# A change to a kernel

A Trainium2 kernel in raw Bass. Each change is traced through the code before it is run; then its result is given, and at the end why.

## The inputs

From the reference program:

~~~python
D_MODEL = 1024
BATCH = 1
SEQ = 512
DEPTH = 2
N_A = DEPTH // 2
N_B = DEPTH - N_A
POOL_WINDOWS = (2, 4, 8, 16)
N_POOL_GROUPS = len(POOL_WINDOWS)
GROUP_CH = D_MODEL // N_POOL_GROUPS
HEAD_DIM = 64
N_Q_HEADS = D_MODEL // HEAD_DIM
N_KV_HEADS = 4
Q_PER_KV = N_Q_HEADS // N_KV_HEADS
WINDOW = 128
BLOCK = 128
ROPE_THETA = 10000.0
ATTN_SCALE = 1.0 / math.sqrt(HEAD_DIM)
NEG_INF = -1e30
D_FF = 2816
CONV_WIDTH = 3
RMS_EPS = 1e-6
DEPTH_2 = 1
PLE_DIM = 256
M_HEADS = 4
M_HEAD_DIM = 128
M_WIDTH = M_HEADS * M_HEAD_DIM
M_CHUNK = 64
A_HEADS = 8
A_KV_GROUPS = 2
A_HEAD_DIM = 64
A_WIDTH = A_HEADS * A_HEAD_DIM
KV_WIDTH = A_KV_GROUPS * A_HEAD_DIM
CMP_BLOCK = 32
CMP_STRIDE = 16
CMP_HIDDEN = 128
SEL_BLOCK = 64
N_SELECT = 16
WINDOW_2 = 512
A_Q_BLOCK = 32
ALIBI_MAX = 8.0
MIX_WIDTH = M_WIDTH + A_WIDTH
IN_WIDTH = 4 * M_WIDTH + 2 * M_HEADS + A_WIDTH + 6 * KV_WIDTH + 3 * A_HEADS
D_FF_2 = 2048
EPS = 1e-6
NEG = -1e30
BIG = 1e30
_drawn_inputs = setup_inputs
def setup_inputs(seed=0):
    out = dict(first_inputs(seed))
    for name, value in second_inputs(seed + 1).items():
        if name != "x":
            out[name + "_2"] = value
    return out
def setup_inputs(seed=0):
    import zlib
    import numpy as np
    out = dict(_drawn_inputs(seed))
    spreads = {}
    factors = {'ffn_conv_b': 3.301,
     'ln1_g_2': 3.012,
     'mlstm_norm_g_2': 6.759,
     'cmp_pos_k_2': 8.0,
     'cmp_pos_v_2': 27.941,
     'cmp_k_w1_2': 3.596,
     'cmp_k_w2_2': 3.654,
     'ln2_g_2': 3.13,
     'conv_b_2': 8.0,
     'ple_norm_g_2': 64.0}
    for name, (base, spread) in spreads.items():
        noise = np.random.default_rng([zlib.crc32(name.encode()), seed]).standard_normal(out[name].shape)
        drawn = base * np.exp(spread * noise) if base else spread * noise
        out[name] = __import__('jax').numpy.asarray(drawn.astype(out[name].dtype))
    for name, factor in factors.items():
        out[name] = (out[name] * factor).astype(out[name].dtype)
    return out
~~~

## The kernel

This version passes the check below. Parts that the changes do not touch are left out, as marked.

~~~python
import math
from contextlib import ExitStack
import numpy as np
import concourse.bass as bass
from concourse import mybir
ALU = mybir.AluOpType
ACT = mybir.ActivationFunctionType
F32 = mybir.dt.float32
F32R = mybir.dt.float32r
I32 = mybir.dt.int32
U32 = mybir.dt.uint32
AX = mybir.AxisListType.X
P = 128
S = 512
D = 1024
KD = 8
# ... lines 17 to 43 left out
def build(nc, A, out):
    with ExitStack() as ctx:
# ... lines 46 to 60 left out
        M = at("M", [P, KD, S], m_at)
# ... lines 62 to 183 left out
        s_sq, s_sum = sem("x_squared"), sem("squares_added")
# ... lines 185 to 321 left out
                                            AHEAD[border][1] - 8 + 2 * (at_ - NSPL) + 1]
                        before = None
                else:
                    split_in[m] = spls[at_]
                if before is not None:
                    had_by[m] = before
                held = [new for new, grow in AHEAD if new - HELD <= m < new and new != first["o"]]
                free_at[at_] = (held[0] if held else m + 1, m)
        BEFORE = {1: 3, 2: first["out0"] - 1, 3: first["o"] - 1, 4: first["in1"] - 1, 5: first["out1"] - 1,
                  6: first["wo2"] - 1, 7: first["in2"] - 1, 8: first["out2"] - 1}
        EXCHANGED = {15: (0,), 27: (1,), 30: (2,), 36: (3, 4)}
        def load(e, n):
            if n >= NRAW:
                e.wait_ge(s_lo, n - NRAW + 1)
            src, width, _ = pieces[n]
            dst = raws[n % NRAW][:, 0:width]
            if len(src.shape) == 3:
                dst = dst.rearrange("p (k c) -> p k c", k=src.shape[1])
            e.dma_start(dst, src).then_inc(s_raw[n % NRAW], 16)
        def high_ahead(e, n):
            for m in due[n]:
                split_high(e, m)
        def low_ahead(e, n):
            for m in due[n]:
                split_low(e, m)
        def split_high(e, n):
            src, width, gain = pieces[n]
            e.wait_ge(s_raw[n % NRAW], 16 * (n // NRAW + 1))
            if n in had_by:
                e.wait_ge(*used[had_by[n]])
            elif n in more_free:
                e.wait_ge(*more_free[n])
            e.activation(split_in[n][0][:, 0:width], raws[n % NRAW][:, 0:width], ACT.Copy,
                         scale=1.0 if gain is None else gain).then_inc(s_hi, 1)
        def split_low(e, n):
            src, width, gain = pieces[n]
            wh, wl = split_in[n]
            raw = raws[n % NRAW][:, 0:width]
            e.wait_ge(s_hi, n + 1)
            if first["z"] <= n < first["z"] + 8:
                e.tensor_tensor(wh[:, GATE_C + 32:GATE_C + 64], raw[:, GATE_C:GATE_C + 32],
                                wh[:, GATE_C:GATE_C + 32].bitcast(F32), ALU.subtract)
            if gain is None:
                e.tensor_tensor(wl[:, 0:width], raw, wh[:, 0:width].bitcast(F32), ALU.subtract).then_inc(s_lo, 1)
            else:
                e.scalar_tensor_tensor(wl[:, 0:width], raw, gain, wh[:, 0:width].bitcast(F32), ALU.mult,
                                       ALU.subtract).then_inc(s_lo, 1)
        GATE_C, GATE_ROWS = 384, 96
        def multiply_gates(e, b, n, xh, xl, start, stop):
            w = split_in[n][0][:, GATE_C - 32:GATE_C + 64]
            e.matmul(b, w, xh, start=start, stop=False, skip_group_check=True)
            return e.matmul(b, w, xl, start=False, stop=stop, skip_group_check=True)
        def multiply(e, n, outs, xh, xl, k, nk, closing=False, joined=False, late=(), part=None):
            wh, wl = split_in[n]
            e.wait_ge(s_lo, n + 1)
            o = 2 * P if part == 1 else 0
            for i, b in enumerate(outs):
                w = b.shape[0]
                if i >= len(outs) - len(late):
                    e.wait_ge(*late[i - len(outs)])
                if w == GATE_ROWS:
                    m = multiply_gates(e, b, n, xh, xl, k == 0, k == nk - 1)
                else:
                    e.matmul(b, wh[:, o:o + w], xh, start=k == 0, stop=False, skip_group_check=joined)
                    e.matmul(b, wh[:, o:o + w], xl, start=False, stop=False, skip_group_check=joined)
                    m = e.matmul(b, wl[:, o:o + w], xh, start=False, stop=k == (nk - HELD - 1 if closing else nk - 1),
                                 skip_group_check=joined)
                if k == nk - 1:
                    m.then_inc(s_acc, 1)
                elif i == len(outs) - 1 and part != 0:
                    m.then_inc(s_used, 1)
                o += w
        LATE = 3
        def multiply_late(e, n, outs, j, k):
            e.wait_ge(s_lo, n + 1)
            o = 0
            for i, b in enumerate(outs[:-1]):
                w = b.shape[0]
                h, l = (x[:, o:o + w] for x in split_in[n])
                e.matmul(b, h, Hh[:, k, :], start=k == 0, stop=False)
# ... lines 402 to 408 stand in the diff
                for i in range(LATE):
                    w = outs[-1].shape[0]
                    h, l = (x[:, o:o + w] for x in split_in[n - k + i])
                    e.matmul(outs[-1], h, Hh[:, i, :], start=i == 0, stop=False)
                    e.matmul(outs[-1], h, Hl[:, i, :], start=False, stop=False)
                    e.matmul(outs[-1], l, Hh[:, i, :], start=False, stop=False).then_inc(s_used, 1)
        def multiply_half(e, b, h, l, xh, xl, half, start, stop):
            c = slice(256 * half, 256 * half + 256)
            e.matmul(b[:, c], h, xh[:, c], start=start, stop=False, skip_group_check=True)
            e.matmul(b[:, c], h, xl[:, c], start=False, stop=False, skip_group_check=True)
            return e.matmul(b[:, c], l, xh[:, c], start=False, stop=stop, skip_group_check=True)
        def turn_squares(e, bank, sq):
            for b in range(4):
                m = e.transpose(bank[:, b * P:(b + 1) * P], sq[:, b * P:(b + 1) * P], ident[:, :])
            m.then_inc(s_stat, 1)
        def variance(e, k, bank):
            e.wait_ge(s_stat, CHAIN_AT[k])
            e.tensor_reduce(st[:, 0:4], bank[:, :].rearrange("p (b c) -> p b c", b=4), AX, ALU.add).then_inc(s_var, 1)
        def root(e, k):
            e.wait_ge(s_var, CHAIN_AT[k])
            e.tensor_tensor(st[:, 4:8], st[:, 0:4], st[:, 128:132], ALU.pow).then_inc(s_rs, 1)
        def spread(e, k, bank):
            e.wait_ge(s_rs, CHAIN_AT[k])
            for b in range(4):
                m = e.matmul(bank[:, b * P:(b + 1) * P], st[:, 4 + b:5 + b].to_broadcast([P, P]), ident[:, :],
                             start=b == 0, stop=True, skip_group_check=True, is_transpose=True)
            m.then_inc(s_spread, 1)
        def keep_root(e, k, bank):
            e.wait_ge(s_spread, SPREAD_AT[k])
            e.activation(RB[:, :], bank[:, :], ACT.Copy).then_inc(s_rb, 1)
        def half_bank(q, half):
            return Q_BANKS[q][POST_BANK + half]
        def half_square(e, q, half, sq, begin, end):
            bank, o = half_bank(q, half), 256 * half
            for b in range(2):
                m = e.matmul(bank[:, o + b:o + b + 1], sq[:, (2 * half + b) * P:(2 * half + b + 1) * P], mean[:, 0:1],
                             start=begin and b == 0, stop=True, skip_group_check=True)
            if end:
                m.then_inc(s_stat, 1)
        def turn_half(e, q, half, part, sq):
            bank = half_bank(q, half)
            for b in range(2):
                m = e.transpose(bank[:, (2 * b + part) * P:(2 * b + part + 1) * P],
                                sq[:, (2 * half + b) * P:(2 * half + b + 1) * P], ident[:, :])
            if part:
                m.then_inc(s_stat, 1)
        def half_sum(e, q, half):
            e.wait_ge(s_stat, CHAIN_AT[POST_CHAIN[q]] - 1 + half)
            e.tensor_reduce(st[:, 2 * half:2 * half + 2], half_bank(q, half)[:, :].rearrange("p (b c) -> p b c", b=2), AX,
                            ALU.add).then_inc(s_var, 1)
        def half_variance(e, q, half):
            e.wait_ge(s_stat, CHAIN_AT[POST_CHAIN[q]] - 1 + half)
            o = 2 * half
            e.tensor_scalar(st[:, o:o + 2], half_bank(q, half)[:, 256 * half:256 * half + 2], EPS, None,
                            ALU.add).then_inc(s_var, 1)
        def half_root(e, q, half):
            e.wait_ge(s_var, CHAIN_AT[POST_CHAIN[q]] - 1 + half)
            o = 2 * half
            e.tensor_tensor(st[:, 4 + o:6 + o], st[:, o:o + 2], st[:, 128:130], ALU.pow).then_inc(s_rs, 1)
        def half_spread(e, q, half):
            e.wait_ge(s_rs, CHAIN_AT[POST_CHAIN[q]] - 1 + half)
            bank, o = half_bank(q, half), 256 - 256 * half
            for b in range(2):
                m = e.matmul(bank[:, o + b * P:o + (b + 1) * P], st[:, 4 + 2 * half + b:5 + 2 * half + b].to_broadcast([P, P]),
                             ident[:, :], start=b == 0, stop=True, skip_group_check=True, is_transpose=True)
            m.then_inc(s_spread, 1)
        def spread_roots(q):
            i = POST_BANK if q < 2 else POST_BANK - 4
            return psum[:, i:i + 2, :].rearrange("p b c -> p (b c)")[:, 256:768]
        EARLY = {4: 3, 5: 4}
        RHS = ((1, 1, "ffn_pre0"), (2, 2, None), (3, 4, "ffn_pre1"), (4, 5, "ln1"), (5, 7, "ln2"), (6, 8, "ple_g"))
        PRE_CHAIN = (2, 4, 6, 8, 9, 10)
        STAT_BANK = 7
        J_BANKS = (banks, banks, turned, turned, turned, turned)
        Q_BANKS = (banks, banks, turned, turned)
        L_BANKS = (banks, turned, turned)
        def rhs_high(e, j, c, half=None):
            v, f, gain = RHS[j]
            if f == 4:
                e.wait_ge(*used[first["o"] + 8 + (3 if c < 4 else 7)])
            elif f == 7 and c < EARLY[4]:
                e.wait_ge(*used[first["wo2"] + 8 + c])
            elif c == 0:
                e.wait_ge(*used[BEFORE[f]])
            e.wait_ge(*x_at(v, c, 1 if half is None else half))
            t = slice(0, S) if half is None else slice(256 * half, 256 * half + 256)
            e.activation(Hh[:, c, t], X[:, c, t], ACT.Copy,
                         scale=1.0 if gain is None else col(gain, c)).then_inc(s_hh, 1)
        def rhs_low(e, j, c, half=None):
            v, f, gain = RHS[j]
            e.wait_ge(s_hh, rhs_at(f, c, 1 if half is None else half))
            t = slice(0, S) if half is None else slice(256 * half, 256 * half + 256)
            e.scalar_tensor_tensor(Hl[:, c, t], X[:, c, t], 1.0 if gain is None else col(gain, c),
                                   Hh[:, c, t].bitcast(F32), ALU.mult, ALU.subtract).then_inc(s_hl, 1)
        def rhs_square(e, j, c):
            v, f, gain = RHS[j]
# ... lines 505 to 516 stand in the diff
                    e.wait_ge(s_gsum, (c + 1) // 2)
                else:
                    e.wait_ge(s_sq, 8 * j + c + 1)
                if c != order[0]:
                    e.wait_ge(s_sum, sum_at(j, order.index(c)))
                if c == order[0]:
                    e.scalar_tensor_tensor(M[:, 0, :], M[:, 0, :], EPS / P, M[:, c, :], ALU.add, ALU.add).then_inc(s_sum, 1)
                else:
                    e.tensor_tensor(M[:, 0, :], M[:, 0, :], M[:, c, :], ALU.add).then_inc(s_sum, 1)
        def gpsimd_sums(e):
            for c in (1, 3):
                e.wait_ge(s_sq, c + 2)
                e.tensor_tensor(M[:, c, :], M[:, c, :], M[:, c + 1, :], ALU.add).then_inc(s_gsum, 1)
        def act_rhs(e, j, k):
            if j < 4:
                if k == 0:
                    for half in range(2):
                        for c in range(3):
                            if half or c > (0 if j == 0 else 1):
                                rhs_high(e, j, c, half)
                            if half == 0 and c == 0:
                                for i in range(1 if j == 0 else 3, 4):
                                    act_take(e, j, i)
                            if j == 0 and 0 < 3 * half + c < 5:
                                split_high(e, 5 + 3 * half + c)
                    rhs_square(e, j, 0)
                elif k < 6:
                    rhs_high(e, j, k + 2)
                    rhs_square(e, j, k)
                    if k == 5:
                        rhs_square(e, j, 6)
                        rhs_square(e, j, 7)
                return
            for c in range(EARLY[j], 4) if k == 0 else range(k + 3, min(k + 4, KD)):
                rhs_high(e, j, c)
            for c in range(2) if k == 0 else range(k + 1, min(k + 2, KD)):
                rhs_square(e, j, c)
        def pe_first_group(e, j, name, nk, outs, free):
            f = RHS[j][1]
            bank = J_BANKS[j][STAT_BANK]
            halved = 3 if j < 4 else 0
            for half in range(2):
                for k in range(halved):
                    n = first[name] + k
                    e.wait_ge(s_hl, rhs_at(f, k, half))
                    if half == 0:
                        e.wait_ge(s_lo, n + 1)
                    wh, wl = split_in[n]
                    o = 0
                    for i, b in enumerate(outs):
                        w = b.shape[0]
                        if k == 0 and half == 0:
                            e.wait_ge(*free[i])
                        if w == GATE_ROWS:
                            c = slice(256 * half, 256 * half + 256)
                            m = multiply_gates(e, b[:, c], n, Hh[:, k, c], Hl[:, k, c], k == 0 and half == 0, False)
                        else:
                            m = multiply_half(e, b, wh[:, o:o + w], wl[:, o:o + w], Hh[:, k, :], Hl[:, k, :], half,
                                              k == 0 and half == 0, False)
                        o += w
                        if half == 0 and (k, i) == ((0, 3) if j == 0 else (1, 2)):
                            half_spread(e, j, 1)
                        if j > 0 and k == 0 and half == 0 and i == 0:
                            e.wait_ge(s_qsum, added_at(j + 1, 0, 0))
                            turn_half(e, j, 1, 0, T[5])
                        if j > 0 and k == 0 and half == 0 and i == 1:
                            e.wait_ge(s_psq, tile_at(j, 7, 1))
                            turn_half(e, j, 1, 1, T[POST_T[j][7]])
                    if half:
                        m.then_inc(s_used, 1)
            for k in range(halved, nk):
# ... lines 588 to 594 stand in the diff
                    spread(e, PRE_CHAIN[j], bank)
        POST_GAIN = ("mix_post0", "ffn_post0", "mix_post1", "ffn_post1")
        POST_CHAIN = (1, 3, 5, 7)
        POST_BANK = 4
        POST_T = ((5, 6, 7, 0, 1, 2, 3, 4),) + ((5, 6, 7, 0, 0, 1, 2, 6),) * 3
        def post_gain(q, c):
            return pgain[:, c:c + 1] if q == 0 else col(POST_GAIN[q], c)
        def post_square(e, q, c, bank, done, scale=ROOT_D):
            e.wait_ge(*done)
            if q == 1 and c == 3:
                e.wait_ge(s_sin, 2)
            e.activation(T[POST_T[q][c]], bank[:, :], ACT.Square, scale=scale).then_inc(s_psq, 1)
        def post_take(e, q, c, bank):
            e.wait_ge(s_psq, tile_at(q, c))
            e.tensor_scalar(M[:, c, :], bank[:, :], post_gain(q, c), None, ALU.mult).then_inc(s_pev, 1)
        def post_pair(e, q, c):
            a, b = T[POST_T[q][c]], T[POST_T[q][c + 1]]
            e.tensor_tensor(a, a, b, ALU.add).then_inc(s_pair, 1)
        def post_merge(e, q, c, d, pair, count):
            a, b = T[POST_T[q][c]], T[POST_T[q][d]]
            e.wait_ge(s_pair, pairs_at(q) + pair)
            if count > 1:
                e.wait_ge(s_merge, count - 1)
            e.tensor_tensor(a, a, b, ALU.add).then_inc(s_merge, 1)
        def pe_close(e, q, name, xh, xl, nk):
            n = first[name] + 2 * nk - HELD
            for half in range(2):
                for i in range(4):
                    bank = Q_BANKS[q][i]
                    if half:
                        e.wait_ge(s_pev, taken_at(q, 4 + i))
                    for k in range(HELD):
                        if half == 0 and i == 0:
                            e.wait_ge(s_lo, n + k + 1)
                        h, l = (x[:, i * P:(i + 1) * P] for x in split_in[n + k])
                        m = multiply_half(e, bank, h, l, xh[:, nk - HELD + k, :], xl[:, nk - HELD + k, :], half, False, k == HELD - 1)
                        if k == HELD - 1:
                            m.then_inc(s_acc, 1)
                        if k == 1 and half and i == 0:
                            e.wait_ge(s_qsum, added_at(q, 1, 0))
                            turn_half(e, q, 0, 0, T[5])
                            e.wait_ge(s_psq, tile_at(q, 7, 0))
                            turn_half(e, q, 0, 1, T[POST_T[q][7]])
                        if k == 3 and half and i == 1:
                            half_spread(e, q, 0)
        def act_close(e, q, name):
            for half in range(2):
                for i in range(4):
                    if half and i > 1:
                        rhs_high(e, q, i - 2, 0)
                    e.wait_ge(s_acc, acc_base[name, 1] + 4 * half + i + 1)
                    if half == 0 and i == 0:
                        e.wait_ge(s_pair, pairs_at(q) + 2)
                    c = slice(256 * half, 256 * half + 256)
                    e.activation(T[POST_T[q][4 + i]][:, c], Q_BANKS[q][i][:, c], ACT.Square,
                                 scale=ROOT_D).then_inc(s_psq, 1)
                    if half and i < 3:
                        act_take(e, q, i)
        def half_take(e, q, i):
            e.wait_ge(s_psq, tile_at(q, 4 + i, 0))
            e.tensor_scalar(M[:, 4 + i, 0:256], Q_BANKS[q][i][:, 0:256], post_gain(q, 4 + i), None,
                            ALU.mult).then_inc(s_pev, 1)
        def act_take(e, q, i):
            e.activation(M[:, 4 + i, 256:512], Q_BANKS[q][i][:, 256:512], ACT.Copy,
                         scale=post_gain(q, 4 + i)).then_inc(s_pea, 1)
        def added_at(q, half, i):
            return 2 * half + i if q == 0 else 6 * q - 2 + 3 * half + i
        def add_square(e, q, i, half):
            n = added_at(q, half, i)
            c = slice(256 * half, 256 * half + 256)
            e.wait_ge(s_merge, MERGES[q])
            e.wait_ge(s_psq, tile_at(q, 4 + i, half))
            if n > 0:
                e.wait_ge(s_qsum, n)
            if q > 0 and i == 0:
                e.scalar_tensor_tensor(T[5][:, c], T[5][:, c], EPS / P, T[POST_T[q][4 + i]][:, c], ALU.add,
                                       ALU.add).then_inc(s_qsum, 1)
            else:
                e.tensor_tensor(T[5][:, c], T[5][:, c], T[POST_T[q][4 + i]][:, c], ALU.add).then_inc(s_qsum, 1)
        def dve_close(e, q):
# ... lines 675 to 684 left out
        def scale_m(e, q, c, half=None):
# ... lines 686 to 692 left out
            e.tensor_tensor(M[:, c, t], M[:, c, t], spread_roots(q)[:, t], ALU.mult).then_inc(s_psc, 1)
        def add_m_dve(e, q, c, half=None):
            e.wait_ge(s_psc, scaled_at(q, c, 1 if half is None else half))
            t = slice(0, S) if half is None else slice(256 * half, 256 * half + 256)
            e.tensor_tensor(X[:, c, t], X[:, c, t], M[:, c, t], ALU.add).then_inc(s_xd, 1)
# ... lines 698 to 736 left out
        def sp_load(e):
# ... lines 738 to 741 left out
            for n in range(4):
                e.dma_start(M[:, 2 * n:2 * n + 2, :].rearrange("p a c -> p (a c)"),
# ... lines 744 to 770 left out
        def act_pool_mixer(e):
# ... lines 772 to 776 left out
            for n in (0, 2):
                e.wait_ge(s_xt[n], 16)
                e.activation(xsq[n][:, :, :], M[:, 2 * n:2 * n + 2, :], ACT.Square,
# ... lines 780 to 788 left out
            for half in range(2):
# ... lines 790 to 796 left out
                if half == 0:
                    for n in (2, 3):
                        e.activation(M[:, n, :], banks[4 + n][:, :], ACT.Copy, scale=pgain[:, n:n + 1]).then_inc(s_pea, 1)
# ... lines 800 to 803 left out
        def dve_pool_mixer(e):
# ... lines 805 to 812 left out
            for half in range(2):
                n = 2 * half + 1
                e.wait_ge(s_xt[n], 16)
                e.tensor_tensor_reduce(xsq[n][:, :, :], M[:, 2 * n:2 * n + 2, :], M[:, 2 * n:2 * n + 2, :], 1.0, 0.0,
# ... lines 817 to 1004 left out
        def act_ffn(e, l):
            j, q, G, nt = FFN_J[l], FFN_Q[l], NG[l], NTILE[l]
            n0 = first[f"in{l}"]
            for g in range(G):
                for k in range(8):
# ... lines 1010 to 1012 left out
                    if 8 * g + k == (8 if l < 2 else 7):
                        keep_root(e, PRE_CHAIN[j], J_BANKS[j][STAT_BANK])
# ... lines 1015 to 1032 left out
        def dve_ffn(e, l):
            j, q, G, nt = FFN_J[l], FFN_Q[l], NG[l], NTILE[l]
            n0 = first[f"in{l}"]
            for g in range(G):
                if g > 1 or g and l == 2:
                    dve_take(e, l, g - 1)
                for k in range(8):
# ... lines 1040 to 1043 left out
                    if l < 2 and g == 1 and k == 0:
                        variance(e, PRE_CHAIN[j], J_BANKS[j][STAT_BANK])
# ... lines 1046 to 1079 left out
        def dve_summed_rhs(e, j, k):
# ... lines 1081 to 1083 left out
            if k == 7:
                variance(e, PRE_CHAIN[j], J_BANKS[j][STAT_BANK])
# ... lines 1086 to 1151 left out
        def exchange(e, t):
# ... lines 1153 to 1158 left out
            for r in range(4):
                e.dma_start(to[32 * r:32 * r + 32, :, :],
                            M[32 * (r ^ 1):32 * (r ^ 1) + 32, m0:m0 + 2, :]).then_inc(s_swap[t % 2], 16)
        def parted(u):
            return u + 1 - (u // 4 + 1)
        def act_turn_copy(e, t):
            name, g, tile, b0, m0 = TURN[t]
            for i in range(2):
# ... lines 1167 to 1171 left out
                e.activation(M[:, m0 + i, :], banks[b0 + i][:, :], ACT.Copy).then_inc(s_tq, 1)
        def dve_cosine(e, t):
# ... lines 1174 to 1180 left out
            for i in range(2):
# ... lines 1182 to 1184 left out
                e.scalar_tensor_tensor(T[COSINE_T[(2 * t + i) % 4]], M[:, m0 + i, :], scale, T[3], ALU.mult,
# ... lines 1186 to 1348 left out
        def act_window(e):
            for what, *i in WIN:
                if what in WIN_PIECE and i[1:] != [0 if what == "o1" else 1]:
# ... lines 1352 to 1358 left out
                    if what == "q0" and k == 0:
                        keep_root(e, PRE_CHAIN[1], banks[STAT_BANK])
# ... lines 1361 to 1377 left out
        def dve_window(e):
            for what, *i in WIN:
                if what in WIN_PIECE and i[1:] != [0 if what == "o1" else 1]:
# ... lines 1381 to 1383 left out
                    if what == "q0" and k == 0:
                        variance(e, PRE_CHAIN[1], J_BANKS[1][STAT_BANK])
# ... lines 1386 to 2017 left out
        def act_second(e):
            for what, *i in MIX:
                if what in MIX_PIECE and i[1:] != [0]:
# ... lines 2021 to 2032 left out
                    if what == "z0" and k == 7:
                        e.wait_ge(s_sum, sum_at(3, 7))
                        load_w1(e, 0, s_w1)
                    if what == "z1" and k == 0:
                        keep_root(e, PRE_CHAIN[3], J_BANKS[3][STAT_BANK])
# ... lines 2038 to 2076 left out
        def dve_second(e):
            step = 0
            for what, *i in MIX:
                if what in MIX_PIECE and i[1:] != [0]:
# ... lines 2081 to 2083 left out
                    if what == "z1" and k == 0:
                        variance(e, PRE_CHAIN[3], J_BANKS[3][STAT_BANK])
# ... lines 2086 to 2236 left out
        FT_SQ = [T[4], T[5], T[6], T[7], M[:, 0, :], M[:, 1, :], M[:, 2, :], M[:, 3, :]]
        def act_ple(e):
# ... lines 2239 to 2246 left out
            keep_root(e, PRE_CHAIN[5], turned[STAT_BANK])
# ... lines 2248 to 2547 left out
~~~

## The check

Each version is built for the chip and then run in the instruction-level simulator with its race detector on. The run must end, and the outputs must be finite and agree with the reference within bounds. A version can fail by a data race, a semaphore race, a deadlock, NaN or inf, wrong values, a read of memory that it has not written, or a refusal by the build. The simulator fills memory that was never written with NaN and refuses most reads of bytes that still belong to an earlier tile.

## Change 1, to the kernel above

~~~diff
--- before.py
+++ after.py
@@ -402,7 +402,10 @@
                 e.matmul(b, h, Hl[:, k, :], start=False, stop=False)
                 e.matmul(b, l, Hh[:, k, :], start=False, stop=False)
                 o += w
-                if k == 1 and i == 1:
+                if j == 3 and k == 0 and i == 1:
+                    e.wait_ge(s_sum, sum_at(j, 7))
+                    turn_squares(e, J_BANKS[j][STAT_BANK], M[:, 0, :])
+                if (k, i) == ((2, 0) if j == 3 else (1, 1)):
                     spread(e, PRE_CHAIN[j], J_BANKS[j][STAT_BANK])
             if k == LATE - 1:
                 e.wait_ge(s_rb, j + 1)
@@ -505,12 +508,13 @@
             e.wait_ge(*x_at(v, c))
             e.activation(M[:, c, :], X[:, c, :], ACT.Square, scale=ROOT_D).then_inc(s_sq, 1)
         SUM_BEFORE = {2: (1,), 3: (2, 3), 4: (4,), 5: (5, 6, 7)}
+        SUM_BEFORE_Z = {5: (1, 2, 3, 4, 5, 6, 7)}
         SUM_BEFORE_LATE = {2: (1, 2), 3: (3,), 4: (4,), 5: (5,), 6: (6, 7)}
         SUM_BEFORE_FIRST = {4: (1,), 5: (5, 3, 6, 7)}
         def sum_at(j, n):
             return 7 * j + n - (2 if j else 0)
         def dve_sums(e, j, k):
-            table = SUM_BEFORE_FIRST if j == 0 else SUM_BEFORE if j < 4 else SUM_BEFORE_LATE
+            table = (SUM_BEFORE_FIRST, SUM_BEFORE, SUM_BEFORE, SUM_BEFORE_Z, SUM_BEFORE_LATE, SUM_BEFORE_LATE)[j]
             order = [c for i in sorted(table) for c in table[i]]
             for c in table.get(k, ()):
                 if j == 0 and c < 5:
@@ -588,7 +592,7 @@
                 e.wait_ge(s_hl, rhs_at(f, k))
                 multiply(e, first[name] + k, outs, Hh[:, k, :], Hl[:, k, :], k, nk, joined=halved > 0,
                          late=free if k == 0 else ())
-                if k == (7 if j < 4 else 6):
+                if j != 3 and k == (7 if j < 4 else 6):
                     e.wait_ge(s_sum, sum_at(j, 7 if j else 5))
                     turn_squares(e, bank, M[:, 0, :])
                 elif k == 7:
~~~

### Trace

1. The hunks, in order.
- Hunk 1, `multiply_late`: for `j == 3` it adds `wait_ge(s_sum, sum_at(j, 7))` and `turn_squares` (four PE transposes of `M[:, 0, :]` into `J_BANKS[3][STAT_BANK]` = `turned[7]`, then `s_stat` +1) at k=0, i=1. It moves `spread` for j=3 from (1,1) to (2,0); `spread` waits on `s_rs`, writes the same bank and increments `s_spread`.
- Hunk 2: new table `SUM_BEFORE_Z`, chosen for j=3 only. It moves the VectorE adds into `M[:, 0, :]` and touches `s_sq` and `s_sum`.
- Hunk 3, `pe_first_group`: `j != 3 and` is added to the `if` that guards `turn_squares`. The `elif k == 7: spread(...)` below it is unchanged.

2. Hunk 2, order and counts. `SUM_BEFORE` gives `order` = 1,2,3,4,5,6,7, and `SUM_BEFORE_Z` gives the same. There are still seven `s_sum` increments, ending at `sum_at(3, 7)` = 21+7−2 = 26. For j=0,1,2,4,5 the tuple picks the same tables as before.
Are the squares ready? c=1 waits `s_sq >= 26` and c=7 waits `s_sq >= 32`. `act_rhs` issues `rhs_square(e, j, k)` at k=0..5, then 6 and 7 at k=5, the same trip that already held c=5,6,7. The first add also reads `M[:, 0, :]`, whose square is count 25, below 26. Each later add waits `sum_at(j, order.index(c))`: 20 for c=2, up to 25 for c=7. All adds are covered.

3. Hunk 3, branch by branch, with `halved` = 3 for j<4.
- j=0,1,2: k=7 makes the `if` true, so `turn_squares` runs, as before.
- j=4,5: k=6 turns, and k=7 goes to the `elif` and spreads, as before.
- j=3: `j != 3` is false on every trip. k=3 to 6 take neither branch. At k=7 the `if` is false, so `elif k == 7` is now true and TensorE runs `spread(e, PRE_CHAIN[3], bank)`. Before the change the `if` caught k=7 for j=3 and the `elif` was unreachable for j<4.
Is k=7 reached for j=3? The old condition `k == (7 if j < 4 else 6)` is the only printed producer of this chain's `s_stat` for j=3, and `act_second` has `what == "z0" and k == 7`. The trip exists.

4. What that `spread` waits for. `PRE_CHAIN[3]` = 8, so its first line is `e.wait_ge(s_rs, CHAIN_AT[8])`. The chain behind that count:
- `root(e, 8)` increments `s_rs` after `wait_ge(s_var, CHAIN_AT[8])`.
- `variance(e, 8, bank)` increments `s_var` after `wait_ge(s_stat, CHAIN_AT[8])`; `dve_second` calls it at `what == "z1" and k == 0`.
- `turn_squares` increments `s_stat`. For j=3 its only remaining call is in `multiply_late` at k=0, i=1.

5. Which comes first on TensorE? `pe_first_group` is the first group (z0). `multiply_late` in the passing code spreads the roots at k=1, which needs the transposes from the first group's k=7 and the `variance` at z1, k=0. So `multiply_late` for j=3 follows `pe_first_group` in TensorE's stream. The calling lines are left out; this order follows from the passing code's own dependency.
After the change TensorE stands at `wait_ge(s_rs, CHAIN_AT[8])` at the end of z0, while the `turn_squares` that starts the chain lies later in the same stream.

6. Could another increment meet the wait? The definition of `CHAIN_AT` is left out. The printed uses show a running count: `half_root` for `POST_CHAIN[2]` = 5 and `POST_CHAIN[3]` = 7 waits at `CHAIN_AT - 1 + half`, and each chain adds the same number to `s_stat`, `s_var` and `s_rs`. The `s_rs` increments in `root` and `half_root` wait on the matching `s_var` count, which waits on the matching `s_stat` count, and for chain 8 only TensorE increments `s_stat`. At the end of z0, TensorE has issued chains up to 7 only, so `s_stat` is one short of `CHAIN_AT[8]` and `s_rs` cannot pass it. Chains 9 and 10 also come later on TensorE. The cycle is TensorE → `s_rs` → `s_var` → `s_stat` → TensorE, on every schedule.

7. Before that point. The TensorE stream is unchanged through `multiply` at k=7. Delaying the sums to k=5 blocks nothing earlier: `act_second` waits for `s_sum >= 26` only at z0, k=7, and that count is still reached. ScalarE writes `M[:, c, :]` before the adds read it, by step 2, so no race is met ahead of the stall.

8. Hunk 1, never reached. Its operands are legal: SBUF source, PSUM destination, same call as before. Past the stall, two faults would remain. `spread` would run twice for chain 8, so `s_spread` would run one ahead of `SPREAD_AT`. Also `load_w1(e, 0, s_w1)` waits only on `s_sum`, with its destination left out. The doubled `spread` and the moved `turn_squares` lie behind the stall.

9. Ranking. The fall-through to `elif k == 7` for j=3 gives a wait that only a later TensorE instruction can satisfy. It is certain, and it precedes the doubled `s_spread` increment and any access in hunk 1. The version is expected to hang at `wait_ge(s_rs, CHAIN_AT[8])` at the end of z0.

Verdict before the run: it deadlocks (chance of passing: 3 in 100).

### Result

The version deadlocked.

~~~text
DeadlockException: Deadlock detected!
simulate(): machine quiescent with 55 timeline(s) still parked — deadlock:
  core 0 I-11823: parked on SemWait { wait: SyncWait { sync_type: semaphore, id: 132, ant_name: Some("mean_square"), wait_mode: sem_ge_imm, wait_value: Some(14), wait_reg: None }, receive_overhead_ns: 7 }
  core 0 I-15162: parked on SemWait { wait: SyncWait { sync_type: semaphore, id: 135, ant_name: Some("root_spread"), wait_mode: sem_ge_imm, wait_value: Some(12), wait_reg: None }, receive_overhead_ns: 8 }
  core 0 I-16506: parked on SemWait { wait: SyncWait { sync_type: semaphore, id: 133, ant_name: Some("variance"), wait_mode: sem_ge_imm, wait_value: Some(14), wait_reg: None }, receive_overhead_ns: 35 }
[cut]
~~~

## Trying a fix

Steps 3 to 6 found this fault. The waits `mean_square` 14, `variance` 14 and `root_spread` 12 likely belong to chain 8's `variance`, `root` and `keep_root`; the message is cut before any TensorE wait on `s_rs`. The repair must keep `j == 3` out of the `elif`.

~~~diff
--- before.py
+++ after.py
@@ -596,5 +596,5 @@
                     e.wait_ge(s_sum, sum_at(j, 7 if j else 5))
                     turn_squares(e, bank, M[:, 0, :])
-                elif k == 7:
+                elif j > 3 and k == 7:
                     spread(e, PRE_CHAIN[j], bank)
         POST_GAIN = ("mix_post0", "ffn_post0", "mix_post1", "ffn_post1")
~~~

With `j > 3` in the `elif`, TensorE leaves z0 and reaches the moved `turn_squares`; chain 8 then spreads once, so `s_spread` again matches `SPREAD_AT`. Two risks stay in left-out lines: `variance` at z1 now needs TensorE's k=0 trip, and `keep_root` needs the piece of k=2 split beforehand. The split lookahead likely covers both, and M[:, 0, :] likely has no writer before `s_rb`. Chance of passing: 80 in 100.

The patched version passed the check.

The run confirms the cure: with `j > 3` in the `elif`, TensorE leaves z0 and the check passes, though the patched version was not run on a chip. No line of the change is given up, and no order is added. The forecast's lookahead and writer of `M[:, 0, :]` were guesses at left-out lines; no fault showed there. The three hunks passed together, so none is proven alone. No second place in the printed lines shows this slip.

## Why change 1 failed

A wait cannot be met by an increment that its own engine issues later in its stream, nor by one that another engine issues only after that. For chain 8 TensorE alone increments `s_stat`, and `s_rs` depends on it through the other engines.

Before the change, the `if` caught k=7 for j<4, so the `elif` ran only for j=4 and j=5, whose squares had been turned at k=6.

A chip would hang as well (not run): the Trainium skill, Debugging Trainium Hangs, names unsatisfiable semaphore waits as a usual cause of a hang.

The trace in hindsight. Step 3 decided it, by following j=3, k=7 into the `elif`; steps 4 and 6 closed the cycle.

Step 5 rested on left-out calling lines and step 6 on the unprinted `CHAIN_AT`. Both runs agree with them: the failing version stalled, and taking j=3 out of the `elif` was enough to let it end. Step 7's claim that nothing stalls or races earlier agrees as well.

Step 8 spoke of two faults behind the stall. The doubled `spread` would have been one, but it came from the same `elif` and went with it. `load_w1` was not one: the patched version still issues it with the `s_sum` wait as its only printed wait (the body of `load_w1` is left out), with `turn_squares` now later, and the check found no race.

To carry over. When a condition is added to an `if` that has an `elif` or an `else`, run the excluded case through that branch as well. When an instruction that increments a semaphore moves later on an engine, check that no earlier wait on that engine depends on it, directly or through other engines.
